# A change to a kernel

A Trainium2 kernel in Tile. Each change is traced through the code before it is run; then its result is given, and at the end why.

## The inputs

From the reference program:

~~~python
D_MODEL = 1024
BATCH = 1
SEQ = 256
DEPTH = 2
RMS_EPS = 1e-6
SSD_WIDTH = D_MODEL
SSD_HEAD_DIM = 64
SSD_HEADS = SSD_WIDTH // SSD_HEAD_DIM
SSD_GROUPS = 2
SSD_HEADS_PER_GROUP = SSD_HEADS // SSD_GROUPS
SSD_STATE = 64
SSD_CONV = 4
SSD_CHUNK = 128
SSD_CONV_DIM = SSD_WIDTH + 2 * SSD_GROUPS * SSD_STATE
GLA_HEADS = 8
GLA_VALUE_WIDTH = D_MODEL
GLA_KEY_WIDTH = D_MODEL // 2
GLA_HEAD_K = GLA_KEY_WIDTH // GLA_HEADS
GLA_HEAD_V = GLA_VALUE_WIDTH // GLA_HEADS
GLA_GATE_RANK = 16
GLA_GATE_NORMALIZER = 16.0
GLA_CHUNK = 64
EVEN_SPLITS = (SSD_WIDTH, SSD_CONV_DIM, SSD_HEADS, GLA_KEY_WIDTH, GLA_KEY_WIDTH, GLA_VALUE_WIDTH, GLA_GATE_RANK, GLA_VALUE_WIDTH)
EVEN_IN_WIDTH = sum(EVEN_SPLITS)
EVEN_MIX_WIDTH = SSD_WIDTH + GLA_VALUE_WIDTH
MOBA_HEADS = 16
MOBA_HEAD_DIM = 64
MOBA_WIDTH = MOBA_HEADS * MOBA_HEAD_DIM
MOBA_BLOCK = 256
MOBA_TOPK = 3
MOBA_Q_CHUNK = 32
ODD_IN_WIDTH = 4 * MOBA_WIDTH
N_EVEN = (DEPTH + 1) // 2
N_ODD = DEPTH // 2
def setup_inputs(seed: int = 0) -> dict:
    key = jax.random.key(seed)
    ks = jax.random.split(key, 20)
    nrm = jax.random.normal
    f32 = jnp.float32
    dt_init = jnp.exp(jax.random.uniform(ks[6], (N_EVEN, SSD_HEADS), f32, np.log(1e-3), np.log(1e-1)))
    return {
        'x': nrm(ks[0], (BATCH, SEQ, D_MODEL), f32),
        'even_norm': 1.0 + 0.02 * nrm(ks[1], (N_EVEN, D_MODEL), f32),
        'even_w_in': nrm(ks[2], (N_EVEN, D_MODEL, EVEN_IN_WIDTH), f32) * D_MODEL ** -0.5,
        'even_conv_w': nrm(ks[3], (N_EVEN, SSD_CONV, SSD_CONV_DIM), f32) * SSD_CONV ** -0.5,
        'even_conv_b': 0.02 * nrm(ks[4], (N_EVEN, SSD_CONV_DIM), f32),
        'even_a_log': jnp.log(jax.random.uniform(ks[5], (N_EVEN, SSD_HEADS), f32, 1.0, 16.0)),
        'even_dt_bias': dt_init + jnp.log(-jnp.expm1(-dt_init)),
        'even_d_skip': 1.0 + 0.1 * nrm(ks[7], (N_EVEN, SSD_HEADS), f32),
        'even_ssd_norm': 1.0 + 0.02 * nrm(ks[8], (N_EVEN, SSD_WIDTH), f32),
        'even_gate_w2': nrm(ks[9], (N_EVEN, GLA_GATE_RANK, GLA_KEY_WIDTH), f32) * GLA_GATE_RANK ** -0.5,
        'even_gate_b': 0.1 * nrm(ks[10], (N_EVEN, GLA_KEY_WIDTH), f32),
        'even_gla_norm': 1.0 + 0.02 * nrm(ks[11], (N_EVEN, GLA_HEAD_V), f32),
        'even_w_out': nrm(ks[12], (N_EVEN, EVEN_MIX_WIDTH, D_MODEL), f32) * EVEN_MIX_WIDTH ** -0.5,
        'odd_norm': 1.0 + 0.02 * nrm(ks[13], (N_ODD, D_MODEL), f32),
        'odd_w_in': nrm(ks[14], (N_ODD, D_MODEL, ODD_IN_WIDTH), f32) * D_MODEL ** -0.5,
        'odd_w_out': nrm(ks[15], (N_ODD, MOBA_WIDTH, D_MODEL), f32) * MOBA_WIDTH ** -0.5,
        'final_norm': 1.0 + 0.02 * nrm(ks[16], (D_MODEL,), f32),
    }
def setup_inputs(seed=0):
    import zlib
    import numpy as np
    out = dict(_drawn_inputs(seed))
    spreads = {}
    factors = {'even_conv_b': 4.038,
     'even_ssd_norm': 5.808,
     'even_gate_b': 3.917,
     'even_gla_norm': 7.981,
     'odd_norm': 8.0,
     'final_norm': 2.857}
    for name, (base, spread) in spreads.items():
        noise = np.random.default_rng([zlib.crc32(name.encode()), seed]).standard_normal(out[name].shape)
        drawn = base * np.exp(spread * noise) if base else spread * noise
        out[name] = jnp.asarray(drawn.astype(out[name].dtype))
    for name, factor in factors.items():
        out[name] = (out[name] * factor).astype(out[name].dtype)
    return out
~~~

## The kernel

This version passes the check below. Parts that the changes do not touch are left out, as marked.

~~~python
import heapq
import numpy as np
import concourse.bass as bass
import concourse.tile as tile
from concourse import mybir
from concourse._compat import with_exitstack
F32 = mybir.dt.float32
F32R = mybir.dt.float32r
AF = mybir.ActivationFunctionType
ALU = mybir.AluOpType
AX = mybir.AxisListType
P = 128
T = 256
D = 1024
KB = D // P
EPS = 1e-6
NEG = -1e30
NW = 7
NWARM = 20
CUTS_A0 = tuple((k, 1) for k in range(8))
AHEAD = 4
DL = {"ss": 1350, "rb": 5000, "gt": 1500, "ac": 7300, "act": 2600, "lg": 2150, "ln": 2250, "cb": 12400,
      "pair0": 11900, "pair1": 9700, "gla0": 650, "glagap": 3650, "gla1": 3350, "gla2": 8700, "r2": 10000,
      "turn": 4150, "rb1": 4000, "at0": 2600, "at2": 4350, "at3": 1800, "gqk": 250}
ORDER_A = (8, 9, "a1", 0, 10, 1, 11, 2, 14, 3, 13, 5, 12, 4, 15, 16, 6, "a3", 7, 17, "a2", "a4")
GLA_NEEDS = ("a3", "a3", "a4", "a4")
C_EN, C_SN, C_ON = 0, 8, 16
C_CW, C_CB, C_GB, C_DS, C_GN = 24, 64, 74, 78, 86
C_DTB, C_AL = 87, 103
C_N = 119
M_ID, M_TRI, M_MASK, M_SEL = 0, 128, 384, 768
M_N = 784
@with_exitstack
def trunk(ctx, tc, xT_d, x_d, cst_d, mat_d, gw2_d, fn_d, wa_d, wb_d, wc_d, wv_d, wp_d, wf_d, out_d):
    nc = tc.nc
    V, S, G, TE = nc.vector, nc.scalar, nc.gpsimd, nc.tensor
    cpool = ctx.enter_context(tc.tile_pool(name="consts", bufs=1))
    wraw = ctx.enter_context(tc.tile_pool(name="wraw", bufs=4))
    whi = ctx.enter_context(tc.tile_pool(name="whi", bufs=NW))
    wlo = ctx.enter_context(tc.tile_pool(name="wlo", bufs=NW))
    big = ctx.enter_context(tc.tile_pool(name="big", bufs=1))
    tmp = ctx.enter_context(tc.tile_pool(name="tmp", bufs=2))
    sm = ctx.enter_context(tc.tile_pool(name="sm", bufs=2))
    psg = ctx.enter_context(tc.tile_pool(name="psg", bufs=4, space=bass.MemoryType.PSUM))
    psm = ctx.enter_context(tc.tile_pool(name="psm", bufs=4, space=bass.MemoryType.PSUM))
    ctx.enter_context(tc.manual_schedule(engines={mybir.EngineType.PE}))
    def pg(name):
        return psg.tile([P, 512], F32, name=name, tag="g")
    def pm(name):
        return psm.tile([P, 512], F32, name=name, tag="m")
    def fetch(src, kbs, cols, name):
        raw = wraw.tile([P, kbs, cols], F32, name="r_" + name, tag="raw")
        nc.sync.dma_start(raw, src)
        return raw
    def split(raw, kbs, cols, name):
        hi = whi.tile([P, kbs, cols], F32R, name="h_" + name, tag="hi")
        lo = wlo.tile([P, kbs, cols], F32R, name="l_" + name, tag="lo")
        S.activation(hi, raw, AF.Copy)
        V.tensor_sub(lo, raw, hi.bitcast(F32))
        return hi, lo
    pieces, index, got, raws = [], {}, [], []
    def plan(key, src, kbs, cols):
        index[key] = len(pieces)
        pieces.append((key, src, kbs, cols))
    def prefetch(end):
        for j in range(len(got), min(len(pieces), end)):
            k_, src, kbs, cols = pieces[j]
            name = "_".join(str(q_) for q_ in k_)
            if j >= len(raws):
                raws.append(fetch(src, kbs, cols, name))
            got.append(split(raws[j], kbs, cols, name))
    def need(key, oldest=None):
        i = index[key]
        prefetch(max(i + 1, min(i + AHEAD, index[oldest or key] + NW)))
        return got[i]
    def plan_tm(name, src):
        for q_ in range(4):
            plan((name, q_), src[:, 2 * q_:2 * q_ + 2, :], 2, src.shape[2])
    for k0, n_ in CUTS_A0:
        plan(("a0", k0), wa_d[0][:, k0:k0 + n_, :], n_, 416)
    for j in ORDER_A:
        if isinstance(j, str):
            plan_tm(j, wa_d[int(j[1])])
        else:
            plan(("b", j), wb_d[j], KB, P)
    for j in range(18, 26):
        plan(("b", j), wb_d[j], KB, P)
    for n in range(2):
        plan_tm(f"c1{n}", wc_d[n, 1])
    for n in range(2):
        plan_tm(f"c0{n}", wc_d[n, 0])
    for n in range(2):
        plan_tm(f"v{n}", wv_d[n])
    for j in range(24):
        plan(("p", j), wp_d[j], KB, P)
    for n in range(2):
        plan_tm(f"f{n}", wf_d[n])
    clock = {"now": 0.0, "seq": 0}
    waiting = []
    def spend(ns):
        clock["now"] += ns
    def spawn(gen, delay=0.0):
        clock["seq"] += 1
        heapq.heappush(waiting, (clock["now"] + delay, clock["seq"], gen))
    def step():
        _, _, gen = heapq.heappop(waiting)
        try:
            spawn(gen, next(gen))
        except StopIteration:
            pass
    def due():
        while waiting and waiting[0][0] <= clock["now"]:
            step()
    def drain():
        while waiting:
            clock["now"] = max(clock["now"], waiting[0][0])
            step()
    def mm(out, lhsT, rhs, start=True, stop=True):
        m, n = lhsT.shape[-1], 1
        for d_ in rhs.shape[1:]:
            n *= d_
        TE.matmul(out, lhsT, rhs, start=start, stop=stop)
        spend(max(m / 1.2, n / 2.4) if lhsT.dtype == F32R else 2 * max(m / 1.2, n / 1.2))
    def tr(out, in_):
        TE.transpose(out, in_, ident)
        spend(107)
    def mm3(ps, ahi, alo, bhi, blo, first, last):
        mm(ps, ahi, bhi, first, False)
        mm(ps, ahi, blo, False, False)
        mm(ps, alo, bhi, False, last)
        due()
    warm = cpool.tile([P, T], F32R, name="warm")
    V.memset(warm.bitcast(F32), 0.0)
    wps = pm("warmp")
    for _ in range(NWARM):
        TE.matmul(wps[:, 0:T], warm[:, 0:P], warm, start=True, stop=True)
    xT = big.tile([P, KB, T], F32, name="xT", tag="xT")
    cst = cpool.tile([P, C_N], F32, name="cst")
    mat = cpool.tile([P, M_N], F32, name="mat")
    gw2 = cpool.tile([16, 512], F32, name="gw2")
    nc.scalar.dma_start(cst, cst_d)
    j = 0
    for k0, n_ in CUTS_A0:
        nc.sync.dma_start(xT[:, k0:k0 + n_, :], xT_d[:, k0:k0 + n_, :])
        for k_, src, kbs, cols in pieces[j:j + (1 if j < len(CUTS_A0) - 1 else 3)]:
            raws.append(fetch(src, kbs, cols, "_".join(str(q_) for q_ in k_)))
        j += 1
    nc.sync.dma_start(mat, mat_d)
    nc.sync.dma_start(gw2, gw2_d)
    ident = mat[:, M_ID:M_ID + P]
    tri = [mat[:, M_TRI + P * i:M_TRI + P * i + P] for i in range(2)]
    mask = mat[:, M_MASK:M_MASK + 3 * P]
    ones = cpool.tile([P, 1], F32, name="ones")
    mhalf = cpool.tile([P, 2], F32, name="mhalf")
    V.memset(ones, 1.0)
    V.memset(mhalf, -0.5)
    scanm = big.tile([P, 16, 64], F32, name="scanm", tag="s3")
    G.memset(scanm, 1.0)
    G.memset(scanm[:, :, 0:1], 0.0)
    hhi = big.tile([P, KB, T], F32R, name="hhi", tag="hhi")
    hlo = big.tile([P, KB, T], F32R, name="hlo", tag="hlo")
    xsq = big.tile([P, KB, T], F32, name="xsq", tag="y")
    kb = 0
    for i, n_ in enumerate(n_ for _, n_ in CUTS_A0):
        for kb in range(kb, kb + n_):
            en = cst[:, C_EN + kb:C_EN + kb + 1]
            if kb % 2:
                S.activation(hhi[:, kb, :], xT[:, kb, :], AF.Copy, scale=en)
            else:
                V.tensor_scalar(hhi[:, kb, :], xT[:, kb, :], en, None, op0=ALU.mult)
            V.scalar_tensor_tensor(hlo[:, kb, :], xT[:, kb, :], en, hhi[:, kb, :].bitcast(F32),
                                   op0=ALU.mult, op1=ALU.subtract)
        kb += 1
        prefetch(i + 1)
    for k4 in range(4):
        sq, src = xsq[:, 2 * k4:2 * k4 + 2, :], xT[:, 2 * k4:2 * k4 + 2, :]
        if k4 % 2:
            S.activation(sq, src, AF.Square)
        else:
            G.tensor_tensor(sq, src, src, op=ALU.mult)
    for a, b, n_ in ((0, 2, 2), (4, 6, 2), (0, 4, 2), (0, 1, 1)):
        G.tensor_tensor(xsq[:, a:a + n_, :], xsq[:, a:a + n_, :], xsq[:, b:b + n_, :], op=ALU.add)
    def rms_from_sum(ss, n, width, name):
        v = sm.tile([P, n], F32, name=name + "_v", tag=name + "_v")
        r = sm.tile([P, n], F32, name=name, tag=name)
        V.tensor_scalar(v, ss, 1.0 / width, EPS, op0=ALU.mult, op1=ALU.add)
        G.tensor_tensor(r, v, mhalf[:, 0:n], op=ALU.pow)
        return r
    def colsum(sq, name):
        ps = pm(name)
        for tt in range(2):
            mm(ps[:, tt:tt + 1], sq[:, tt * P:tt * P + P], ones)
        return ps
    def row_bcast(cols, name):
        ps = pm(name)
        for tt, c in enumerate(cols):
            tr(ps[:, tt * P:tt * P + P], c.to_broadcast([P, P]))
        return ps
    rb = cpool.tile([P, T], F32, name="rb")
    rhalf, rsq, rsv, rsh = (cpool.tile([P, 2], F32, name=n_) for n_ in ("rhalf", "rsq", "rsv", "rsh"))
    env = {}
    v = big.tile([P, 2, D], F32, name="v", tag="v")
    gs = big.tile([P, 2, D], F32, name="gs", tag="gs")
    dtr = sm.tile([P, 2, 16], F32, name="dtr", tag="dtr", bufs=1)
    glr = sm.tile([P, 2, 16], F32, name="glr", tag="glr", bufs=1)
    def tm_evac(c, tt, ps):
        r = env["rcol"][:, tt:tt + 1]
        lo, hi = c * 416 - 32, c * 416 + 416 - 32
        if c == 0:
            V.scalar_tensor_tensor(dtr[:, tt, :], ps[:, 0:16], r, cst[:, C_DTB:C_DTB + 16], op0=ALU.mult, op1=ALU.add)
            V.tensor_scalar(glr[:, tt, :], ps[:, 16:32], r, None, op0=ALU.mult)
        vlo, vhi = max(lo, 0), min(hi, D)
        if vhi > vlo:
            S.activation(v[:, tt, vlo:vhi], ps[:, vlo - lo:vhi - lo], AF.Copy, scale=rsq[:, tt:tt + 1])
        glo, ghi = max(lo - D, 0), hi - D
        if ghi > glo:
            n = ghi - glo
            th = tmp.tile([P, 416], F32, name=f"gth{c}_{tt}", tag="t2")
            src = ps[:, glo + D - lo:ghi + D - lo]
            S.activation(th[:, 0:n], src, AF.Tanh, scale=rhalf[:, tt:tt + 1])
            V.scalar_tensor_tensor(gs[:, tt, glo:ghi], th[:, 0:n], 1.0, src, op0=ALU.add, op1=ALU.mult)
    def gemm_tm(name, hi8, lo8, cols, outs, cuts=((0, 2), (2, 2), (4, 2), (6, 2))):
        for q_, (k0, n_) in enumerate(cuts):
            hi, lo = need((name, k0 if name == "a0" else q_))
            for tt in range(2):
                for j in range(n_):
                    kb = k0 + j
                    mm3(outs[tt][:, 0:cols], hi8[:, kb, tt * P:tt * P + P], lo8[:, kb, tt * P:tt * P + P],
                        hi[:, j, :], lo[:, j, :], kb == 0, kb == KB - 1)
    def gemm_a(c):
        ps = [pg(f"pa{c}_{tt}") for tt in range(2)]
        cuts = CUTS_A0 if c == 0 else ((0, 2), (2, 2), (4, 2), (6, 2))
        gemm_tm(f"a{c}", hhi, hlo, 416, ps, cuts)
        return ps
    def gemm_fm(key, hi8, lo8, name):
        hi, lo = need(key)
        ps = pg(name)
        for kb in range(KB):
            mm3(ps[:, 0:T], hi[:, kb, :], lo[:, kb, :], hi8[:, kb, :], lo8[:, kb, :], kb == 0, kb == KB - 1)
        return ps[:, 0:T]
    def gemm_b(blk):
        return gemm_fm(("b", blk), hhi, hlo, f"pb{blk}")
    def st(name):
        return sm.tile([P, 2, 16], F32, name=name, tag=name, bufs=1)
    na, se, sd, s1, s2, sp, mx, dt, dta = (st(n) for n in ("na", "se", "sd", "s1", "s2", "sp", "mx", "dt", "dta"))
    cwh = cpool.tile([P, 50], F32, name="cwh")
    ea = cpool.tile([P, 16], F32, name="ea")
    acs = st("acs")
    acT = cpool.tile([16, T], F32, name="acT")
    ahl = cpool.tile([P, T], F32R, name="ahl")
    sel = cpool.tile([P, 16], F32R, name="sel")
    G.memset(ahl.bitcast(F32), 0.0)
    glT = cpool.tile([16, T], F32, name="glT")
    gab = big.tile([P, 4, T], F32, name="gab", tag="s0")
    gmn = big.tile([P, 4, T], F32, name="gmn", tag="s1")
    gcs = big.tile([P, 16, 64], F32, name="gcs", tag="s2")
    flat = lambda a: a.rearrange("p a b -> p (a b)")
    def co_first(ps):
        env["rcol"] = rcol = rms_from_sum(colsum(xsq[:, 0, :], "ss1")[:, 0:2], 2, D, "rcol")
        V.tensor_scalar(rhalf, rcol, 0.5, None, op0=ALU.mult)
        V.tensor_tensor(rsq, rcol, rcol, op=ALU.mult)
        V.tensor_scalar(rsv, rsq, 1.0 / P, None, op0=ALU.mult)
        V.tensor_scalar(rsh, rsq, 0.5, None, op0=ALU.mult)
        V.tensor_scalar(cwh, cst[:, C_CW:C_CW + 50], 0.5, None, op0=ALU.mult)
        S.activation(ea, cst[:, C_AL:C_AL + 16], AF.Exp)
        for tt in range(2):
            tm_evac(0, tt, ps[tt])
        yield DL["rb"]
        S.activation(rb, row_bcast([rcol[:, tt:tt + 1] for tt in range(2)], "rbp")[:, 0:T], AF.Copy)
        env["rb"] = True
        V.scalar_tensor_tensor(na, dtr, -1.0, dtr, op0=ALU.mult, op1=ALU.min)
        S.activation(se, na, AF.Exp)
        V.tensor_scalar(sd, se, 2.0, None, op0=ALU.add)
        V.reciprocal(sd, sd)
        V.tensor_tensor(s1, se, sd, op=ALU.mult)
        V.tensor_tensor(s2, s1, s1, op=ALU.mult)
# ... lines 277 to 279 left out
        V.scalar_tensor_tensor(sp, sp, 1.0, s1, op0=ALU.add, op1=ALU.mult)
        V.tensor_scalar(mx, dtr, 0.0, None, op0=ALU.max)
        V.scalar_tensor_tensor(dt, sp, 2.0, mx, op0=ALU.mult, op1=ALU.add)
# ... lines 283 to 285 left out
        for tt in range(2):
# ... lines 287 to 290 left out
        for tt in range(2):
# ... lines 292 to 298 left out
        for tt in range(2):
# ... lines 300 to 312 left out
        S.activation(gab, gab, AF.Exp, scale=-1.0)
        S.activation(gab, gab, AF.Ln, bias=1.0)
        yield DL["ln"]
        V.tensor_sub(gmn, gmn, gab)
        V.tensor_tensor_scan(flat(gcs), flat(scanm), flat(gmn), 0.0, op0=ALU.mult, op1=ALU.add)
        env["gcs"] = True
    xs = big.tile([P, KB, T], F32, name="xs", tag="xT")
    bc = big.tile([P, 2, T], F32, name="bc", tag="bc")
    pads = []
    for i in range(2):
        pd = cpool.tile([P, T + 4], F32, name=f"pad{i}")
        G.memset(pd[:, 0:4], 0.0)
        pads.append(pd)
    def co_conv(blk, ps):
# ... lines 327 to 330 left out
        u = tmp.tile([P, T], F32, name=f"cu{blk}", tag="t1a")
# ... lines 332 to 335 left out
        th = tmp.tile([P, T], F32, name=f"cth{blk}", tag="t1b")
        S.activation(th, u, AF.Tanh)
        dst = xs[:, blk, :] if blk < 8 else bc[:, blk - 8, :]
        V.scalar_tensor_tensor(dst, th, 1.0, u, op0=ALU.add, op1=ALU.mult)
# ... lines 340 to 344 left out
    y = big.tile([P, KB, T], F32, name="y", tag="y")
    def co_cb():
        yield DL["cb"]
        for g in range(2):
            r = slice(64 * g, 64 * g + 64)
            ps = pm(f"cb{g}")
            mm(ps[:, 0:T], bc[r, 0, 0:P], bc[r, 1, :])
            mm(ps[:, T:T + P], bc[r, 0, P:T], bc[r, 1, P:T])
            sb = big.tile([P, 3 * P], F32, name=f"cbT{g}", tag=f"cbT{g}")
            S.activation(sb, ps[:, 0:3 * P], AF.Copy)
            cbT.append(sb)
    def co_pair(blk):
        yield DL["pair0"]
        tp = pm(f"xtp{blk}")
        for tt in range(2):
            tr(tp[:, tt * P:tt * P + P], xs[:, blk, tt * P:tt * P + P])
        xdt = tmp.tile([P, 2, 2, 64], F32, name=f"xdt{blk}", tag="t1c")
        V.tensor_tensor(xdt, tp[:, 0:T].rearrange("p (a b c) -> p a b c", a=2, b=2),
                        dt[:, :, 2 * blk:2 * blk + 2][:, :, :, None].to_broadcast([P, 2, 2, 64]), op=ALU.mult)
        e = tmp.tile([P, 2, 3, P], F32, name=f"e{blk}", tag="t3")
# ... lines 365 to 372 left out
        S.activation(ef, ef, AF.Exp, scale=-1.0)
# ... lines 374 to 380 left out
        rows = [slice(64 * j, 64 * j + 64) for j in range(2)]
# ... lines 382 to 387 left out
    q = big.tile([P, 4, T], F32, name="q", tag="obhi")
    k = big.tile([P, 4, T], F32, name="k", tag="oblo")
# ... lines 390 to 392 left out
    def co_gla_qk():
# ... lines 394 to 396 left out
        e1 = big.tile([P, 16, 64], F32, name="e1", tag="s0")
        e2 = big.tile([P, 16, 64], F32, name="e2", tag="s1")
        e3 = big.tile([P, 16, 64], F32, name="e3", tag="s3")
        e4 = big.tile([P, 16, 64], F32, name="e4", tag="s4")
        dl = cpool.tile([P, 4, 4], F32, name="dl")
        V.tensor_tensor(e2, gcs, gcs[:, :, 32:33].to_broadcast(full), op=ALU.subtract)
        V.tensor_tensor(e4, gcs[:, :, 63:64].to_broadcast(full), gcs, op=ALU.subtract)
        S.activation(e1, e2, AF.Exp, scale=1.0 / 16)
        S.activation(e2, e2, AF.Exp, scale=-1.0 / 16)
        S.activation(e3, gcs, AF.Exp, scale=1.0 / 16)
        S.activation(e4, e4, AF.Exp, scale=1.0 / 16)
        S.activation(dl.rearrange("p a b -> p (a b)"), gcs[:, :, 63], AF.Exp, scale=1.0 / 16)
        env["gla"] = (e1, e2, e3, e4, dl)
        V.scalar_tensor_tensor(e1, qf, 0.125, e1, op0=ALU.mult, op1=ALU.mult)
        V.scalar_tensor_tensor(e3, qf, 0.125, e3, op0=ALU.mult, op1=ALU.mult)
        V.tensor_tensor(e2, kf, e2, op=ALU.mult)
        V.tensor_tensor(e4, kf, e4, op=ALU.mult)
        qs = big.tile([P, 4, 2, 64], F32, name="qs", tag="qs")
        ks = big.tile([P, 4, 2, 64], F32, name="ks", tag="ks")
# ... lines 416 to 422 left out
        env["ob"] = tuple(big.tile([P, KB, T], F32R, name=n_, tag=n_) for n_ in ("obhi", "oblo"))
        env["gqk"] = True
    def co_gla_pair(b):
        e1, e2, e3, e4, dl = env["gla"]
        qs, ks = env["qs"], env["ks"]
        rows = [slice(64 * j, 64 * j + 64) for j in range(2)]
        heads = [2 * b, 2 * b + 1]
        sps = [pm(f"gs{h}") for h in heads]
        blkv = lambda a, r, c0, n: a[r, 4 * b + c0:4 * b + c0 + n, :].rearrange("p a b -> p (a b)")
        for sp_, r in zip(sps, rows):
            mm(sp_[:, 0:P], blkv(e2, r, 0, 2), blkv(e1, r, 0, 2))
        for sp_, r in zip(sps, rows):
            mm(sp_[:, P:2 * P], ks[r, b, :, :].rearrange("p a b -> p (a b)"),
               qs[r, b, :, :].rearrange("p a b -> p (a b)"))
        for sp_, r in zip(sps, rows):
# ... lines 438 to 442 left out
        for h, sp_ in zip(heads, sps):
            sT = tmp.tile([P, 3, P], F32, name=f"sT{h}", tag="t1d")
# ... lines 445 to 451 left out
        for h, sT in zip(heads, sTs):
# ... lines 453 to 457 left out
            sq = tmp.tile([P, T], F32, name=f"osq{h}", tag="t1e")
            ss = sm.tile([P, 2], F32, name=f"oss{h}", tag="oss")
# ... lines 460 to 462 left out
            rr = sm.tile([P, 2], F32, name=f"rr{h}", tag="rr")
# ... lines 464 to 467 left out
            ob = tmp.tile([P, T], F32, name=f"ob{h}", tag="t1f")
            for tt in range(2):
                V.scalar_tensor_tensor(ob[:, tt * P:tt * P + P], op[:, tt * P:tt * P + P], rr[:, tt:tt + 1],
                                       gs[:, tt, vc], op0=ALU.mult, op1=ALU.mult)
            obs.append(ob)
        yield DL["gla2"]
        obhi, oblo = env["ob"]
        gn = cst[:, C_GN:C_GN + 1]
        for h, ob in zip(heads, obs):
            tp = pm(f"obt{h}")
            for tt in range(2):
                tr(tp[:, tt * P:tt * P + P], ob[:, tt * P:tt * P + P])
            S.activation(obhi[:, h, :], tp[:, 0:T], AF.Copy, scale=gn)
            V.scalar_tensor_tensor(oblo[:, h, :], tp[:, 0:T], gn, obhi[:, h, :].bitcast(F32),
                                   op0=ALU.mult, op1=ALU.subtract)
    def co_gla():
        for b in range(4):
            while "gqk" not in env or any(f"a{c}" not in env for c in range(1, int(GLA_NEEDS[b][1]) + 1)):
                yield 200
            yield DL["gla0"] if b == 0 else DL["glagap"]
            spawn(co_gla_pair(b))
    ps = gemm_a(0)
    spawn(co_first(ps), DL["ss"])
    spawn(co_gla())
    due()
    for blk in ORDER_A:
        if isinstance(blk, str):
            ps = gemm_a(int(blk[1]))
            for tt in range(2):
                tm_evac(int(blk[1]), tt, ps[tt])
            env[blk] = True
            continue
        ps = gemm_b(blk)
        if blk < 10:
            spawn(co_conv(blk, ps))
            due()
        else:
            S.activation((q if blk < 14 else k)[:, (blk - 10) % 4, :], ps, AF.Copy)
            env["nqk"] = env.get("nqk", 0) + 1
            if env["nqk"] == 8:
                spawn(co_gla_qk())
    x1 = big.tile([P, 2, D], F32, name="x1", tag="xT")
    nc.scalar.dma_start(x1, x_d)
    ylate = {}
    acc = cpool.tile([P, T], F32, name="yacc")
    def gate_block(b, ps):
        u = tmp.tile([P, T], F32, name=f"zu{b}", tag="t1a")
        V.scalar_tensor_tensor(u, ps, 0.5, rb, op0=ALU.mult, op1=ALU.mult)
        th = tmp.tile([P, T], F32, name=f"zth{b}", tag="t1b")
        S.activation(th, u, AF.Tanh)
        V.scalar_tensor_tensor(th, th, 1.0, u, op0=ALU.add, op1=ALU.mult)
        V.tensor_tensor(y[:, b, :], y[:, b, :], th, op=ALU.mult)
        sq = tmp.tile([P, T], F32, name=f"ysq{b}", tag="t1g")
        S.activation(sq, y[:, b, :], AF.Square)
        if b == 0:
            G.tensor_copy(acc, sq)
        else:
            G.tensor_tensor(acc, acc, sq, op=ALU.add)
    for b in range(KB):
        gate_block(b, gemm_b(18 + b))
    drain()
    obhi, oblo = env["ob"]
    yhi = big.tile([P, KB, T], F32R, name="yhi", tag="v")
    ylo = big.tile([P, KB, T], F32R, name="ylo", tag="gs")
    for b in range(KB):
        sn = cst[:, C_SN + b:C_SN + b + 1]
        S.activation(yhi[:, b, :], y[:, b, :], AF.Copy, scale=sn)
        V.scalar_tensor_tensor(ylo[:, b, :], y[:, b, :], sn, yhi[:, b, :].bitcast(F32),
                               op0=ALU.mult, op1=ALU.subtract)
    def co_r2():
        yield DL["r2"]
        env["r2"] = rms_from_sum(colsum(acc, "ss2")[:, 0:2], 2, D, "r2")
    spawn(co_r2())
    for n in range(2):
        ps = [pg(f"pc1_{n}_{tt}") for tt in range(2)]
        gemm_tm(f"c1{n}", obhi, oblo, 512, ps)
        cs = slice(512 * n, 512 * n + 512)
        for tt in range(2):
            V.tensor_tensor(x1[:, tt, cs], x1[:, tt, cs], ps[tt], op=ALU.add)
    def part(ps, name, hi8, lo8, tt, kbs, oldest=None):
        for kb in kbs:
            hi, lo = need((name, kb // 2), oldest)
            mm3(ps, hi8[:, kb, tt * P:tt * P + P], lo8[:, kb, tt * P:tt * P + P], hi[:, kb % 2, :], lo[:, kb % 2, :],
                kb == 0, kb == KB - 1)
    def gemm_tt(name, hi8, lo8, tag):
        for tt in range(2):
            ps = pg(f"{tag}{tt}")
            part(ps, name, hi8, lo8, tt, range(KB), (name, 0) if tt == 0 else None)
            yield tt, ps
    ssn = sm.tile([P, 2, 2], F32, name="ssn", tag="ssn", bufs=1)
    h1hi = big.tile([P, KB, T], F32R, name="h1hi", tag="hhi")
    h1lo = big.tile([P, KB, T], F32R, name="h1lo", tag="hlo")
    def co_turn(tt, n):
        yield DL["turn"]
        tp = pm(f"htp{tt}{n}")
        for j in range(4):
            tr(tp[:, j * P:j * P + P], x1[:, tt, 512 * n + j * P:512 * n + j * P + P])
        for j in range(4):
            kb = 4 * n + j
            on = cst[:, C_ON + kb:C_ON + kb + 1]
            S.activation(h1hi[:, kb, tt * P:tt * P + P], tp[:, j * P:j * P + P], AF.Copy, scale=on)
            V.scalar_tensor_tensor(h1lo[:, kb, tt * P:tt * P + P], tp[:, j * P:j * P + P], on,
                                   h1hi[:, kb, tt * P:tt * P + P].bitcast(F32), op0=ALU.mult, op1=ALU.subtract)
    r1 = cpool.tile([P, 2], F32, name="r1")
    rq = cpool.tile([P, 2], F32, name="rq")
    rb1 = cpool.tile([P, T], F32, name="rb1")
    def co_norm():
        s = sm.tile([P, 2], F32, name="sn", tag="sn")
        V.tensor_tensor(s, ssn[:, :, 0], ssn[:, :, 1], op=ALU.add)
        V.tensor_scalar(s, s, 1.0 / D, EPS, op0=ALU.mult, op1=ALU.add)
        G.tensor_tensor(r1, s, mhalf, op=ALU.pow)
        V.tensor_scalar(rq, r1, -0.125, None, op0=ALU.mult)
        env["r1"] = True
        yield DL["rb1"]
        S.activation(rb1, row_bcast([r1[:, tt:tt + 1] for tt in range(2)], "rb1p")[:, 0:T], AF.Copy)
    for n in range(2):
        cs = slice(512 * n, 512 * n + 512)
        for tt, ps in gemm_tt(f"c0{n}", yhi, ylo, f"pc0{n}"):
            r2 = env["r2"]
            V.scalar_tensor_tensor(x1[:, tt, cs], ps, r2[:, tt:tt + 1], x1[:, tt, cs], op0=ALU.mult, op1=ALU.add)
            jk = tmp.tile([P, 512], F32, name=f"j{n}{tt}", tag="t2")
            S.activation(jk, x1[:, tt, cs], AF.Square, accum_out=ssn[:, tt, n:n + 1])
            spawn(co_turn(tt, n))
            due()
    spawn(co_norm())
    va = big.tile([P, 2, D], F32, name="va", tag="y")
    for n in range(2):
        for tt, ps in gemm_tt(f"v{n}", h1hi, h1lo, f"pv{n}"):
            S.activation(va[:, tt, 512 * n:512 * n + 512], ps, AF.Copy, scale=r1[:, tt:tt + 1])
            due()
    oghi = big.tile([P, KB, T], F32R, name="oghi", tag="obhi")
    oglo = big.tile([P, KB, T], F32R, name="oglo", tag="oblo")
    rows = [slice(64 * j, 64 * j + 64) for j in range(2)]
    halves = ((0, slice(0, P)), (1, slice(P, 3 * P)))
    def co_attn(pr, qt, kt, ops):
        yield DL["at0"]
        sps = [pm(f"as{pr}_{j}") for j in range(2)]
        for j, r in enumerate(rows):
            mm(sps[j][:, 0:P], qt[0][r, 0:P], kt[0][r, 0:P])
        for i, (a_, b_) in enumerate(((1, 1), (1, 2), (2, 1))):
            for j, r in enumerate(rows):
                mm(sps[j][:, P:3 * P], qt[a_][r, :], kt[b_][r, :], i == 0, i == 2)
        pts = [tmp.tile([P, 3 * P], F32, name=f"pt{pr}_{j}", tag="t1d") for j in range(2)]
        for j in range(2):
            pt = pts[j]
            nm = sm.tile([P, 2], F32, name=f"nm{pr}_{j}", tag="nm")
            sme = sm.tile([P, 2], F32, name=f"sme{pr}_{j}", tag="sme")
            for tt, cs in halves:
                V.tensor_tensor_reduce(out=pt[:, cs], in0=sps[j][:, cs], in1=mask[:, cs], scale=rq[:, tt:tt + 1],
                                       scalar=3e38, op0=ALU.add, op1=ALU.min, accum_out=nm[:, tt:tt + 1])
                S.activation(pt[:, cs], pt[:, cs], AF.Exp, scale=-1.0, bias=nm[:, tt:tt + 1],
                             accum_out=sme[:, tt:tt + 1])
            V.reciprocal(sme, sme)
            for tt, cs in halves:
                V.tensor_scalar(pt[:, cs], pt[:, cs], sme[:, tt:tt + 1], None, op0=ALU.mult)
        yield DL["at2"]
        pTs = []
        for j in range(2):
            tp = pm(f"ptp{pr}_{j}")
            for i in range(3):
                tr(tp[:, i * P:i * P + P], pts[j][:, i * P:i * P + P])
            pT = tmp.tile([P, 3 * P], F32, name=f"pT{pr}_{j}", tag="t3")
            S.activation(pT, tp[:, 0:3 * P], AF.Copy)
            pTs.append(pT)
        yield DL["at3"]
        hc = [slice(64 * (2 * pr + j), 64 * (2 * pr + j) + 64) for j in range(2)]
        for j, r in enumerate(rows):
            mm(ops[r, 0:T], va[:, 0, hc[j]], pTs[j][:, 0:T], True, False)
        for j, r in enumerate(rows):
            mm(ops[r, P:T], va[:, 1, hc[j]], pTs[j][:, T:3 * P], False, True)
        while ("z", pr) not in env:
            yield 300
        og = tmp.tile([P, T], F32, name=f"og{pr}", tag="t1f")
        V.tensor_tensor(og, ops[:, 0:T], env[("z", pr)], op=ALU.mult)
        S.activation(oghi[:, pr, :], og, AF.Copy)
        V.tensor_sub(oglo[:, pr, :], og, oghi[:, pr, :].bitcast(F32))
    for pr in range(8):
        qk = []
        for i in range(2):
            ps = gemm_fm(("p", 3 * pr + i), h1hi, h1lo, f"pp{pr}_{i}")
            t_ = tmp.tile([P, T], F32, name=f"qk{pr}_{i}", tag=("t1a", "t1c")[i])
            n_ = (P, T)[i]
            hi = big.tile([P, n_], F32R, name=f"qkh{pr}_{i}", tag=(("cbT0", "cbT1"), ("qs", "ks"))[i][pr % 2])
            lo = big.tile([P, n_], F32R, name=f"qkl{pr}_{i}", tag=(("s3", "s4"), ("bc", "gs"))[i][pr % 2])
            if i == 0:
                S.activation(t_[:, 0:P], ps[:, 0:P], AF.Copy)
                S.activation(hi, ps[:, P:T], AF.Copy)
                V.tensor_sub(lo, ps[:, P:T], hi.bitcast(F32))
            else:
                V.tensor_tensor(t_, ps, rb1, op=ALU.mult)
                S.activation(hi, t_, AF.Copy)
                V.tensor_sub(lo, t_, hi.bitcast(F32))
            qk.append((t_, hi, lo))
        ops = pm(f"ao{pr}")
        spawn(co_attn(pr, *qk, ops))
        ps = gemm_fm(("p", 3 * pr + 2), h1hi, h1lo, f"pp{pr}_2")
        th = tmp.tile([P, T], F32, name=f"mth{pr}", tag="t1b")
        zs = tmp.tile([P, T], F32, name=f"zs{pr}", tag="t1e")
        V.scalar_tensor_tensor(zs, ps, 0.5, rb1, op0=ALU.mult, op1=ALU.mult)
        S.activation(th, zs, AF.Tanh)
        V.scalar_tensor_tensor(zs, th, 1.0, zs, op0=ALU.add, op1=ALU.mult)
        env[("z", pr)] = zs
    fnb = big.tile([P, D], F32, name="fnb", tag="s2")
    nc.scalar.dma_start(fnb, fn_d.to_broadcast([P, D]))
    ssf = sm.tile([P, 2, 3], F32, name="ssf", tag="ssf", bufs=1)
    def add_res(c0, c1, tt, ps, i):
        cs = slice(c0, c1)
        V.tensor_tensor(x1[:, tt, cs], x1[:, tt, cs], ps, op=ALU.add)
        jk = tmp.tile([P, 512], F32, name=f"jf{c0}{tt}", tag="t2")
        S.activation(jk[:, 0:c1 - c0], x1[:, tt, cs], AF.Square, accum_out=ssf[:, tt, i:i + 1])
    def scale_w(c0, c1, tt):
        V.tensor_tensor(x1[:, tt, c0:c1], x1[:, tt, c0:c1], fnb[:, c0:c1], op=ALU.mult)
    def finish(tt, s, last):
        rv = sm.tile([P, 2], F32, name=f"rv{tt}", tag="rv")
        V.tensor_scalar(rv[:, 0:1], last, 1.0 / D, s, op0=ALU.mult, op1=ALU.add)
        G.tensor_tensor(rv[:, 1:2], rv[:, 0:1], mhalf[:, 0:1], op=ALU.pow)
        r = rv[:, 1:2]
        o = big.tile([P, D], F32, name=f"o{tt}", tag=f"s{tt}")
        S.activation(o[:, 0:512], x1[:, tt, 0:512], AF.Copy, scale=r)
        nc.scalar.dma_start(out_d[tt * P:tt * P + P, 0:512], o[:, 0:512])
        V.tensor_scalar(o[:, 512:D], x1[:, tt, 512:D], r, None, op0=ALU.mult)
        nc.sync.dma_start(out_d[tt * P:tt * P + P, 512:D], o[:, 512:D])
    pf = {(n, tt): pg(f"pf{n}_{tt}") for n in range(2) for tt in range(2)}
    lead = range(KB - 1)
    part(pf[0, 0], "f0", oghi, oglo, 0, lead, ("f0", 0))
    part(pf[0, 1], "f0", oghi, oglo, 1, lead)
    part(pf[1, 0], "f1", oghi, oglo, 0, lead, ("f0", 3))
    drain()
    sf = sm.tile([P, 2], F32, name="sf", tag="sf", bufs=1)
    for n in range(2):
        part(pf[n, 0], f"f{n}", oghi, oglo, 0, (KB - 1,), ("f0", 3))
        add_res(512 * n, 512 * n + 512, 0, pf[n, 0], n)
        scale_w(512 * n, 512 * n + 512, 0)
    V.tensor_scalar(sf[:, 0:1], ssf[:, 0, 0:1], 1.0 / D, EPS, op0=ALU.mult, op1=ALU.add)
    finish(0, sf[:, 0:1], ssf[:, 0, 1:2])
    part(pf[0, 1], "f0", oghi, oglo, 1, (KB - 1,), ("f0", 3))
    add_res(0, 512, 1, pf[0, 1], 0)
    scale_w(0, 512, 1)
    for i, ps in enumerate((pf[1, 1], pm("pflast"))):
        for kb in range(KB):
            hi, lo = need(("f1", kb // 2), ("f1", 0) if i == 0 else None)
            c = slice(256 * i, 256 * i + 256)
            mm3(ps[:, 0:256], oghi[:, kb, P:T], oglo[:, kb, P:T], hi[:, kb % 2, c], lo[:, kb % 2, c],
                kb == 0, kb == KB - 1)
        with tc.high_priority():
            add_res(512 + 256 * i, 768 + 256 * i, 1, ps[:, 0:256], 1 + i)
        scale_w(512 + 256 * i, 768 + 256 * i, 1)
        if i == 0:
            V.tensor_tensor(sf[:, 1:2], ssf[:, 1, 0:1], ssf[:, 1, 1:2], op=ALU.add)
            V.tensor_scalar(sf[:, 1:2], sf[:, 1:2], 1.0 / D, EPS, op0=ALU.mult, op1=ALU.add)
    finish(1, sf[:, 1:2], ssf[:, 1, 2:3])
def _pack(inp):
# ... lines 720 to 727 left out
    def tile_kc(w):
        m = w.reshape(-1, KB, P, 2, 512).transpose(3, 0, 2, 1, 4)
        return np.ascontiguousarray(m)
# ... lines 731 to 738 left out
    cst[:, C_GN] = a["even_gla_norm"][0]
    cst[:, C_DTB:C_DTB + 16] = a["even_dt_bias"][0][None, :]
    cst[:, C_AL:C_AL + 16] = a["even_a_log"][0][None, :]
    i = np.arange(P)
    mat = np.zeros((P, M_N), f)
    mat[:, M_ID:M_ID + P] = np.eye(P, dtype=f)
    mat[:, M_TRI:M_TRI + P] = -(i[:, None] > i[None, :]).astype(f)
    mat[:, M_TRI + P:M_TRI + 2 * P] = (i[:, None] <= i[None, :]).astype(f)
    low = np.where(i[None, :] <= i[:, None], 0.0, NEG).astype(f)
    mat[:, M_MASK:M_MASK + P] = low
    mat[:, M_MASK + 2 * P:M_MASK + 3 * P] = low
# ... lines 750 to 753 left out
    return {
# ... lines 755 to 757 left out
        "mat": mat,
        "gw2": np.ascontiguousarray(a["even_gate_w2"][0]),
        "fn": a["final_norm"].reshape(1, D),
        "wa": tile_cols(np.concatenate([dtw, gl, vw, gw], axis=1), 416),
# ... lines 762 to 767 left out
_ORDER = ["xT", "x", "cst", "mat", "gw2", "fn", "wa", "wb", "wc", "wv", "wp", "wf"]
def kernel(**inputs):
    import concourse.bacc as bacc
    from concourse.bass_utils import run_bass_kernel_spmd
    arrays = {"in_" + n: v for n, v in _pack(inputs).items()}
    nc = bacc.Bacc("TRN2", target_bir_lowering=False, num_devices=1)
    args = [nc.dram_tensor("in_" + n, arrays["in_" + n].shape, F32, kind="ExternalInput").ap() for n in _ORDER]
    args.append(nc.dram_tensor("out", (T, D), F32, kind="ExternalOutput").ap())
    with tile.TileContext(nc) as tc:
        trunk(tc, *args)
    r = run_bass_kernel_spmd(nc, [arrays], core_ids=[0])
    return r.results[0]["out"].reshape(1, T, D)
~~~

## The check

Each version is built for the chip and then run in the instruction-level simulator with its race detector on. The run must end, and the outputs must be finite and agree with the reference within bounds. A version can fail by a data race, a semaphore race, a deadlock, NaN or inf, wrong values, a read of memory that it has not written, or a refusal by the build. The simulator fills memory that was never written with NaN and refuses most reads of bytes that still belong to an earlier tile. Tile gives a tile its slot at its first write; tiles of one tag take their slots in the order in which the code first writes them, while other ready work may be reordered; a deadlock over slots is found when the kernel is built.

## Change 1, to the kernel above

~~~diff
--- before.py
+++ after.py
@@ -21,7 +21,7 @@
 AHEAD = 4
 DL = {"ss": 1350, "rb": 5000, "gt": 1500, "ac": 7300, "act": 2600, "lg": 2150, "ln": 2250, "cb": 12400,
       "pair0": 11900, "pair1": 9700, "gla0": 650, "glagap": 3650, "gla1": 3350, "gla2": 8700, "r2": 10000,
-      "turn": 4150, "rb1": 4000, "at0": 2600, "at2": 4350, "at3": 1800, "gqk": 250}
+      "turn": 4150, "rb1": 4000, "at0": 2600, "at2": 5000, "at1": 3700, "at3": 1800, "gqk": 250}
 ORDER_A = (8, 9, "a1", 0, 10, 1, 11, 2, 14, 3, 13, 5, 12, 4, 15, 16, 6, "a3", 7, 17, "a2", "a4")
 GLA_NEEDS = ("a3", "a3", "a4", "a4")
 C_EN, C_SN, C_ON = 0, 8, 16
@@ -91,8 +91,9 @@
         plan_tm(f"c0{n}", wc_d[n, 0])
     for n in range(2):
         plan_tm(f"v{n}", wv_d[n])
-    for j in range(24):
-        plan(("p", j), wp_d[j], KB, P)
+    for g in range(4):
+        for j in (0, 1, 3, 4, 2, 5):
+            plan(("p", 6 * g + j), wp_d[6 * g + j], KB, P)
     for n in range(2):
         plan_tm(f"f{n}", wf_d[n])
     clock = {"now": 0.0, "seq": 0}
@@ -129,7 +130,7 @@
         mm(ps, ahi, blo, False, False)
         mm(ps, alo, bhi, False, last)
         due()
-    warm = cpool.tile([P, T], F32R, name="warm")
+    warm = big.tile([P, T], F32R, name="warm", tag="s0")
     V.memset(warm.bitcast(F32), 0.0)
     wps = pm("warmp")
     for _ in range(NWARM):
@@ -137,7 +138,7 @@
     xT = big.tile([P, KB, T], F32, name="xT", tag="xT")
     cst = cpool.tile([P, C_N], F32, name="cst")
     mat = cpool.tile([P, M_N], F32, name="mat")
-    gw2 = cpool.tile([16, 512], F32, name="gw2")
+    gw2 = big.tile([16, 512], F32, name="gw2", tag="s4")
     nc.scalar.dma_start(cst, cst_d)
     j = 0
     for k0, n_ in CUTS_A0:
@@ -599,74 +600,85 @@
     oglo = big.tile([P, KB, T], F32R, name="oglo", tag="oblo")
     rows = [slice(64 * j, 64 * j + 64) for j in range(2)]
     halves = ((0, slice(0, P)), (1, slice(P, 3 * P)))
-    def co_attn(pr, qt, kt, ops):
+    def co_attn(g, qks):
+        prs = (2 * g, 2 * g + 1)
         yield DL["at0"]
-        sps = [pm(f"as{pr}_{j}") for j in range(2)]
-        for j, r in enumerate(rows):
-            mm(sps[j][:, 0:P], qt[0][r, 0:P], kt[0][r, 0:P])
-        for i, (a_, b_) in enumerate(((1, 1), (1, 2), (2, 1))):
+        sps = {}
+        for pr, (qt, kt) in zip(prs, qks):
             for j, r in enumerate(rows):
-                mm(sps[j][:, P:3 * P], qt[a_][r, :], kt[b_][r, :], i == 0, i == 2)
-        pts = [tmp.tile([P, 3 * P], F32, name=f"pt{pr}_{j}", tag="t1d") for j in range(2)]
-        for j in range(2):
-            pt = pts[j]
-            nm = sm.tile([P, 2], F32, name=f"nm{pr}_{j}", tag="nm")
-            sme = sm.tile([P, 2], F32, name=f"sme{pr}_{j}", tag="sme")
-            for tt, cs in halves:
-                V.tensor_tensor_reduce(out=pt[:, cs], in0=sps[j][:, cs], in1=mask[:, cs], scale=rq[:, tt:tt + 1],
-                                       scalar=3e38, op0=ALU.add, op1=ALU.min, accum_out=nm[:, tt:tt + 1])
-                S.activation(pt[:, cs], pt[:, cs], AF.Exp, scale=-1.0, bias=nm[:, tt:tt + 1],
-                             accum_out=sme[:, tt:tt + 1])
-            V.reciprocal(sme, sme)
-            for tt, cs in halves:
-                V.tensor_scalar(pt[:, cs], pt[:, cs], sme[:, tt:tt + 1], None, op0=ALU.mult)
+                sps[pr, j] = pm(f"as{pr}_{j}")
+                mm(sps[pr, j][:, 0:P], qt[0][r, 0:P], kt[0][r, 0:P])
+            for i, (a_, b_) in enumerate(((1, 1), (1, 2), (2, 1))):
+                for j, r in enumerate(rows):
+                    mm(sps[pr, j][:, P:3 * P], qt[a_][r, :], kt[b_][r, :], i == 0, i == 2)
+        pts, pTs = {}, {}
+        for pr in prs:
+            for j in range(2):
+                sp_ = sps[pr, j]
+                pt = pts[pr, j] = tmp.tile([P, 3 * P], F32, name=f"pt{pr}_{j}", tag="t1d", bufs=4)
+                nm = sm.tile([P, 2], F32, name=f"nm{pr}_{j}", tag="nm")
+                sme = sm.tile([P, 2], F32, name=f"sme{pr}_{j}", tag="sme")
+                for tt, cs in halves:
+                    V.tensor_tensor_reduce(out=pt[:, cs], in0=sp_[:, cs], in1=mask[:, cs], scale=rq[:, tt:tt + 1],
+                                           scalar=3e38, op0=ALU.add, op1=ALU.min, accum_out=nm[:, tt:tt + 1])
+                    S.activation(pt[:, cs], pt[:, cs], AF.Exp, scale=-1.0, bias=nm[:, tt:tt + 1],
+                                 accum_out=sme[:, tt:tt + 1])
+                V.reciprocal(sme, sme)
+                for tt, cs in halves:
+                    V.tensor_scalar(pt[:, cs], pt[:, cs], sme[:, tt:tt + 1], None, op0=ALU.mult)
         yield DL["at2"]
-        pTs = []
-        for j in range(2):
-            tp = pm(f"ptp{pr}_{j}")
-            for i in range(3):
-                tr(tp[:, i * P:i * P + P], pts[j][:, i * P:i * P + P])
-            pT = tmp.tile([P, 3 * P], F32, name=f"pT{pr}_{j}", tag="t3")
-            S.activation(pT, tp[:, 0:3 * P], AF.Copy)
-            pTs.append(pT)
-        yield DL["at3"]
-        hc = [slice(64 * (2 * pr + j), 64 * (2 * pr + j) + 64) for j in range(2)]
-        for j, r in enumerate(rows):
-            mm(ops[r, 0:T], va[:, 0, hc[j]], pTs[j][:, 0:T], True, False)
-        for j, r in enumerate(rows):
-            mm(ops[r, P:T], va[:, 1, hc[j]], pTs[j][:, T:3 * P], False, True)
-        while ("z", pr) not in env:
+        for pr in prs:
+            for j in range(2):
+                tp = pm(f"ptp{pr}_{j}")
+                for i in range(3):
+                    tr(tp[:, i * P:i * P + P], pts[pr, j][:, i * P:i * P + P])
+                pT = tmp.tile([P, 3 * P], F32, name=f"pT{pr}_{j}", tag="t3", bufs=4)
+                S.activation(pT, tp[:, 0:3 * P], AF.Copy)
+                pTs[pr, j] = pT
+            yield DL["at1"] if pr == prs[0] else DL["at3"]
+        ops = pm(f"ao{g}")
+        for n, pr in enumerate(prs):
+            hc = [slice(64 * (2 * pr + j), 64 * (2 * pr + j) + 64) for j in range(2)]
+            for j, r in enumerate(rows):
+                mm(ops[r, n * T:n * T + T], va[:, 0, hc[j]], pTs[pr, j][:, 0:T], True, False)
+            for j, r in enumerate(rows):
+                mm(ops[r, n * T + P:n * T + T], va[:, 1, hc[j]], pTs[pr, j][:, T:3 * P], False, True)
+        while ("z", prs[1]) not in env:
             yield 300
-        og = tmp.tile([P, T], F32, name=f"og{pr}", tag="t1f")
-        V.tensor_tensor(og, ops[:, 0:T], env[("z", pr)], op=ALU.mult)
-        S.activation(oghi[:, pr, :], og, AF.Copy)
-        V.tensor_sub(oglo[:, pr, :], og, oghi[:, pr, :].bitcast(F32))
-    for pr in range(8):
-        qk = []
-        for i in range(2):
-            ps = gemm_fm(("p", 3 * pr + i), h1hi, h1lo, f"pp{pr}_{i}")
-            t_ = tmp.tile([P, T], F32, name=f"qk{pr}_{i}", tag=("t1a", "t1c")[i])
-            n_ = (P, T)[i]
-            hi = big.tile([P, n_], F32R, name=f"qkh{pr}_{i}", tag=(("cbT0", "cbT1"), ("qs", "ks"))[i][pr % 2])
-            lo = big.tile([P, n_], F32R, name=f"qkl{pr}_{i}", tag=(("s3", "s4"), ("bc", "gs"))[i][pr % 2])
-            if i == 0:
-                S.activation(t_[:, 0:P], ps[:, 0:P], AF.Copy)
-                S.activation(hi, ps[:, P:T], AF.Copy)
-                V.tensor_sub(lo, ps[:, P:T], hi.bitcast(F32))
-            else:
-                V.tensor_tensor(t_, ps, rb1, op=ALU.mult)
-                S.activation(hi, t_, AF.Copy)
-                V.tensor_sub(lo, t_, hi.bitcast(F32))
-            qk.append((t_, hi, lo))
-        ops = pm(f"ao{pr}")
-        spawn(co_attn(pr, *qk, ops))
-        ps = gemm_fm(("p", 3 * pr + 2), h1hi, h1lo, f"pp{pr}_2")
-        th = tmp.tile([P, T], F32, name=f"mth{pr}", tag="t1b")
-        zs = tmp.tile([P, T], F32, name=f"zs{pr}", tag="t1e")
-        V.scalar_tensor_tensor(zs, ps, 0.5, rb1, op0=ALU.mult, op1=ALU.mult)
-        S.activation(th, zs, AF.Tanh)
-        V.scalar_tensor_tensor(zs, th, 1.0, zs, op0=ALU.add, op1=ALU.mult)
-        env[("z", pr)] = zs
+        for n, pr in enumerate(prs):
+            og = tmp.tile([P, T], F32, name=f"og{pr}", tag="t1f")
+            V.tensor_tensor(og, ops[:, n * T:n * T + T], env[("z", pr)], op=ALU.mult)
+            S.activation(oghi[:, pr, :], og, AF.Copy)
+            V.tensor_sub(oglo[:, pr, :], og, oghi[:, pr, :].bitcast(F32))
+    for g in range(4):
+        qks = []
+        for pr in (2 * g, 2 * g + 1):
+            qk = []
+            for i in range(2):
+                ps = gemm_fm(("p", 3 * pr + i), h1hi, h1lo, f"pp{pr}_{i}")
+                t_ = tmp.tile([P, T], F32, name=f"qk{pr}_{i}", tag=("t1a", "t1c")[i])
+                n_ = (P, T)[i]
+                hi = big.tile([P, n_], F32R, name=f"qkh{pr}_{i}", tag=(("cbT0", "cbT1"), ("qs", "ks"))[i][pr % 2])
+                lo = big.tile([P, n_], F32R, name=f"qkl{pr}_{i}", tag=(("s3", "s4"), ("bc", "gs"))[i][pr % 2])
+                if i == 0:
+                    S.activation(t_[:, 0:P], ps[:, 0:P], AF.Copy)
+                    S.activation(hi, ps[:, P:T], AF.Copy)
+                    V.tensor_sub(lo, ps[:, P:T], hi.bitcast(F32))
+                else:
+                    V.tensor_tensor(t_, ps, rb1, op=ALU.mult)
+                    S.activation(hi, t_, AF.Copy)
+                    V.tensor_sub(lo, t_, hi.bitcast(F32))
+                qk.append((t_, hi, lo))
+            qks.append(qk)
+        spawn(co_attn(g, qks))
+        for pr in (2 * g, 2 * g + 1):
+            ps = gemm_fm(("p", 3 * pr + 2), h1hi, h1lo, f"pp{pr}_2")
+            th = tmp.tile([P, T], F32, name=f"mth{pr}", tag="t1b")
+            zs = tmp.tile([P, T], F32, name=f"zs{pr}", tag="t1e", bufs=4)
+            V.scalar_tensor_tensor(zs, ps, 0.5, rb1, op0=ALU.mult, op1=ALU.mult)
+            S.activation(th, zs, AF.Tanh)
+            V.scalar_tensor_tensor(zs, th, 1.0, zs, op0=ALU.add, op1=ALU.mult)
+            env[("z", pr)] = zs
     fnb = big.tile([P, D], F32, name="fnb", tag="s2")
     nc.scalar.dma_start(fnb, fn_d.to_broadcast([P, D]))
     ssf = sm.tile([P, 2, 3], F32, name="ssf", tag="ssf", bufs=1)
~~~

### Trace

1. The diff, hunk by hunk.
- `DL`: `"at2"` goes from 4350 to 5000 and `"at1": 3700` is new. These move only the trace order.
- Plan: weight pieces `("p", 6g+j)` are planned in the order 0,1,3,4,2,5. This touches the `raw`, `hi` and `lo` slots.
- `warm` moves from `cpool` to `big`, tag `s0`.
- `gw2` moves from `cpool` to `big`, tag `s4`.
- `co_attn(g, qks)` handles two pairs: four `sps` banks on tag `m`, `pt` on `t1d` with `bufs=4`, `pT` on `t3` with `bufs=4`, and one `ops` bank for both pairs.
- Main loop: q and k for both pairs come first, then both z blocks; `zs` on `t1e` gets `bufs=4`.

2. Plan order. For g=0 the loop needs p0, p1 (pr 0), p3, p4 (pr 1), then p2, p5. For g=3 it needs 18, 19, 21, 22, 20, 23. The plan matches, each key carries `wp_d[6 * g + j]` under its own index, and the lookahead stays at `i + AHEAD`.

3. `warm` on `s0`. Its readers are the 20 warm-up matmuls at the head of the PE queue. The next `s0` tile is `gab`, written in `co_first` long after those, so no cycle forms.

4. `gw2` on `s4`. The next tile of the tag is `e4`. Can `e4` be written before `gw2` is last read? The use of `gw2` is in left-out lines of `co_first`. The printed line `V.tensor_tensor(e4, gcs[:, :, 63:64]..., gcs, ...)` reads `gcs`, the scan at the end of `co_first`, so the first write of `e4` follows that chain. Nothing printed reads `gw2` later.

5. Do `bufs` values agree within a tag? The printed earlier tiles `sT` (`t1d`), `e` (`t3`) and `sq` (`t1e`) give no `bufs` and take the pool's 2, while the new tiles ask 4. How the builder treats the mix is not shown in the kernel, and the Trainium skill does not say. This is an open risk; the verdict does not rest on it.

6. SBUF growth per partition if 4 slots hold.
- `t3` is sized by `e`, `[P, 2, 3, P]` fp32 = 3072 B, so two more slots add 6144 B.
- `t1d` is 1536 B, adding 3072 B. `t1e` is 1024 B, adding 2048 B. The total added is 11264 B.
- `warm` saves 1024 B and `gw2` 2048 B, since both fit in 4096 B slots. The net is +8192 B.

7. Does the total fit? The passing version, from the printed tiles, in KiB:
- Weights: the largest piece is 4096 B, and (4+7+7)×4 = 72.
- `big`: `xT`, `hhi`, `hlo`, `y`, `v`, `gs`, `obhi`, `oblo` at 8 each = 64; `s0` to `s4` at 4 each = 20; `bc`, `qs`, `ks` at 2 each = 6; `cbT0`, `cbT1` 3. The sum is 93.
- `tmp`, two slots each: `t2` 4, `t1a` 2, `t1b` 2, `t1c` 2, `t3` 6, `t1d` 3, `t1e` 2, `t1f` 2, `t1g` 2 = 25.
- `cpool` in bytes: `warm` 1024, `cst` 476, `mat` 3136, `gw2` 2048, `rb` 1024, `cwh` 200, `acT` 1024, `ahl` 1024, `glT` 1024, pads 2080, `acc` 1024, `rb1` 1024, and small tiles about 300, giving about 15400.
- `sm`: twelve tiles of 128 B plus small ones, about 2000 B.

In bytes this is 73728 + 95232 + 25600 + 15400 + 2000 = about 211960. The Trainium skill, page "SBUF — State Buffer", gives 224 KiB active and about 208 KiB (212992 B) once the 16 KiB descriptor scratch is reserved. The printed tiles alone leave about 1000 B, before padding and before any tile in left-out lines.

8. After the change the total is about 211960 + 8192 = 220150 B. That is about 7 KiB above 212992 and below 229376. With the scratch reserved, as that page states for trn2, the pools no longer fit. The moves of `warm` and `gw2` return only 3072 of the 11264 B. The pools are all entered on `ctx` and live for the whole kernel, so no pool shares its space with another over time. The build runs out of SBUF.

9. If 4 were ignored instead, would two slots suffice? On `t1d`, `pt0_0` and `pt0_1` take the slots. `pt1_0` waits for the transposes of `pt0_0`, which need `ptp0_0` on tag `m`. The four `m` slots hold `as0_0`, `as0_1`, `as1_0`, `as1_1`, and `as0_0` frees after its reduces, so the transposes can proceed. On `t3`, `pT1_0` waits for the `ops` matmuls reading `pT0_0`. Those are traced after the `ptp1_*` transposes, which do not depend on the copies. `ptp1_0` and `ptp1_1` hold two banks, and `ops` gets one that `ptp0_*` freed. No cycle shows here.

10. PSUM tag `m` with four slots. The order per group is as×4, ptp×4, `ao`. Do groups overlap badly?
- `mm3` spends 3×107 = 320 per kb, so one `gemm_fm` is 2560 and a group is 15360 plus attention work.
- `co_attn(g)` runs scores at +2600, transposes near +8700 and +13000, and output matmuls near +15500. The next spawn comes near +18000, with scores near +20600.
- `ao{g}` is read by `og` directly, since both z blocks exist by about +6200.

Each `sps` frees through V reduces that need no later PE work, so the ring turns.

11. Tags `t1a`, `t1c`, `cbT`, `qs`/`ks`, `s3`/`s4`, `bc`/`gs` hold exactly two pairs. The q of group g+1 is evacuated more than 5120 + 2560 after the spawn, past the scores, so its slot's readers sit earlier on PE. `zs` of group g+1 comes after `og` of group g in trace order. Both close.

12. Two groups share the `ops` bank. For n=0, the `start=True` matmuls clear rows 0:64 and 64:128 separately and write columns 0:256. The second pair adds on 128:256 and closes the group. For n=1, `start=True` then clears the bank's bits. The Trainium skill, page "PSUM — Partial Sum Buffer", states that this clears bits and leaves data. Pair 0 is finished and is only read afterwards, so its columns stay right. Columns 256:512 stay inside the bank.

13. The score matmuls keep the earlier structure: columns 0:128 are a closed group before the group on 128:384 starts. The j=0 and j=1 row tiles go to different `pm` tiles, hence different banks. Moving the `pm` call inside the j loop changes no operand.

14. Weighing. Indices, accumulation flags and slot rings close on printed lines. The fault met first is at build: the extra slots add a net 8192 B to a layout with roughly 1000 B free under the 208 KiB limit. The mixed `bufs` on three tags could also be refused, which falls in the same class. A pass would need either more usable SBUF than that limit or the extra slots not being counted. The forecast is a refusal by the build.

Verdict before the run: the build refuses it (chance of passing: 14 in 100).

### Result

The version was refused by the build.

~~~text
AssertionError: In a pool, same tags must have the same bufs, align_bytes and offset, but bufs 4 != 2 or align_bytes 32 != 32 or offset None != None for t1e
  line 789, in kernel: trunk(tc, *args)
  line 677, in trunk: zs = tmp.tile([P, T], F32, name=f"zs{pr}", tag="t1e", bufs=4)
~~~

## Trying a fix

Step 5 raised this: `zs` at line 677 asks 4 on `t1e`, while `osq` takes the pool's 2. `pt` on `t1d` and `pT` on `t3` repeat the slip. All three need the default, because step 8 leaves no room for four slots. The `lead` edits mend another fault, given in the forecast.

~~~diff
--- before.py
+++ after.py
@@ -616,5 +616,5 @@
             for j in range(2):
                 sp_ = sps[pr, j]
-                pt = pts[pr, j] = tmp.tile([P, 3 * P], F32, name=f"pt{pr}_{j}", tag="t1d", bufs=4)
+                pt = pts[pr, j] = tmp.tile([P, 3 * P], F32, name=f"pt{pr}_{j}", tag="t1d")
                 nm = sm.tile([P, 2], F32, name=f"nm{pr}_{j}", tag="nm")
                 sme = sm.tile([P, 2], F32, name=f"sme{pr}_{j}", tag="sme")
@@ -633,5 +633,5 @@
                 for i in range(3):
                     tr(tp[:, i * P:i * P + P], pts[pr, j][:, i * P:i * P + P])
-                pT = tmp.tile([P, 3 * P], F32, name=f"pT{pr}_{j}", tag="t3", bufs=4)
+                pT = tmp.tile([P, 3 * P], F32, name=f"pT{pr}_{j}", tag="t3")
                 S.activation(pT, tp[:, 0:3 * P], AF.Copy)
                 pTs[pr, j] = pT
@@ -675,5 +675,5 @@
             ps = gemm_fm(("p", 3 * pr + 2), h1hi, h1lo, f"pp{pr}_2")
             th = tmp.tile([P, T], F32, name=f"mth{pr}", tag="t1b")
-            zs = tmp.tile([P, T], F32, name=f"zs{pr}", tag="t1e", bufs=4)
+            zs = tmp.tile([P, T], F32, name=f"zs{pr}", tag="t1e")
             V.scalar_tensor_tensor(zs, ps, 0.5, rb1, op0=ALU.mult, op1=ALU.mult)
             S.activation(th, zs, AF.Tanh)
@@ -701,5 +701,5 @@
         nc.sync.dma_start(out_d[tt * P:tt * P + P, 512:D], o[:, 512:D])
     pf = {(n, tt): pg(f"pf{n}_{tt}") for n in range(2) for tt in range(2)}
-    lead = range(KB - 1)
+    lead = range(KB - 2)
     part(pf[0, 0], "f0", oghi, oglo, 0, lead, ("f0", 0))
     part(pf[0, 1], "f0", oghi, oglo, 1, lead)
@@ -708,10 +708,10 @@
     sf = sm.tile([P, 2], F32, name="sf", tag="sf", bufs=1)
     for n in range(2):
-        part(pf[n, 0], f"f{n}", oghi, oglo, 0, (KB - 1,), ("f0", 3))
+        part(pf[n, 0], f"f{n}", oghi, oglo, 0, (KB - 2, KB - 1), ("f0", 3))
         add_res(512 * n, 512 * n + 512, 0, pf[n, 0], n)
         scale_w(512 * n, 512 * n + 512, 0)
     V.tensor_scalar(sf[:, 0:1], ssf[:, 0, 0:1], 1.0 / D, EPS, op0=ALU.mult, op1=ALU.add)
     finish(0, sf[:, 0:1], ssf[:, 0, 1:2])
-    part(pf[0, 1], "f0", oghi, oglo, 1, (KB - 1,), ("f0", 3))
+    part(pf[0, 1], "f0", oghi, oglo, 1, (KB - 2, KB - 1), ("f0", 3))
     add_res(0, 512, 1, pf[0, 1], 0)
     scale_w(0, 512, 1)
~~~

Two slots suffice: `pt1_0` waits for earlier transposes, `pT1_0` for pair 0's output matmuls, which precede pair 1's on PE. The second fault: `lead` reads `oghi[:, 6, :]` near +11100 after the last spawn, but the paired `co_attn(3)` writes it near +16500. Blocks 6 and 7 now follow `drain()`, with their weight pieces still held. The moved tiles save 3072 B. Left-out tiles and the shared `ops` bank remain risks, so a pass is likely. Chance of passing: 83 in 100.

The patched version passed the check.

The run confirms that defaults on three tags, with the `lead` edits, let the version build and pass, though not on a chip; this cures the refusal. It gives up the extra slots and part of `lead`. No run tested the `lead` edits alone. "All three need the default" is false: four slots on `t1e` alone, asked for at `osq` too, add 2048 B, less than the 3072 B saved. "near +11100" omits the first pair's transposes; the read comes near +11700. The write is later than the +16500 given: the output matmuls start near +17500 and spend 2560, so it is traced near +20050.

## Why change 1 failed

The rule comes from the message: tiles of one tag in one pool must agree in `bufs`, `align_bytes` and `offset`, a default included. Before the change no printed tile of these tags named a count.

The second fault's rule: a read must be traced after the first write of its bytes, or it reads bytes that its tile has not written. Separate pairs used to put block 6 before `lead` reached it; by the code's clock, pairing reversed that. No run showed this.

On a chip. The build refuses this version, so no program exists and nothing reaches a chip.

The trace in hindsight. The refusal was forecast from the wrong cause. Steps 8 and 14 blamed SBUF space; the real cause stood in step 5, as "an open risk".

Step 14 is false in "The fault met first is at build: the extra slots add a net 8192 B", and step 8's "The build runs out of SBUF" is not what happened: the assertion came first. The overflow itself is not run, and its margin of about 1000 B rested on estimates for `cpool` and `sm`. The patched version adds no slot, so its pass does not test it. That pass does bear out step 9, that two slots suffice.

Step 4 rested on left-out lines for the read of `gw2`. The times in step 10 are too early. The coroutine first runs one `mm3` after its spawn and resumes only at a `due()`, so the scores come near +3200. They spend about 2130, so both z blocks exist near +7250, not +6200. The transposes come near +10450 and +14950, the output matmuls near +17500, and the next spawn near +21300, not +18000. No step carried these times on to `lead`, which reads block 6 of `oghi` before the last group writes it.

To carry over. When a change adds or alters `bufs=` on a `tile()` call, list every other tile of that tag in the same pool, including those that take the pool's default; a mismatch is refused by the build. When it delays a coroutine's last write, also recheck every later reader traced before `drain()`.
